# A change to a kernel

A Trainium2 kernel in Tile. Each change is traced through the code before it is run; then its result is given, and at the end why.

## The inputs

From the reference program:

~~~python
D_MODEL = 2048
BATCH = 1
SEQ = 256
DEPTH = 1
CHUNK = 64
Q_BLOCK = 128
CONV_WIDTH = D_MODEL // 2
ATTN_WIDTH = D_MODEL - CONV_WIDTH
CONV_KERNEL = 31
N_HEADS = 8
V_HEAD_DIM = ATTN_WIDTH // N_HEADS
QK_HEAD_DIM = V_HEAD_DIM // 2
D_FF = 5632
N_MOD = 9
IN_WIDTH = 2 * CONV_WIDTH + 3 * ATTN_WIDTH
EPS = 1e-6
NEG_INF = -1e30
kernel_name = 'hybrid_conformer_diffattn_macaron_block'
_drawn_inputs = setup_inputs
def setup_inputs(seed: int = 0) -> dict:
    key = jax.random.key(seed)
    ks = jax.random.split(key, 26)
    f32 = jnp.float32
    D, L = D_MODEL, DEPTH
    def nrm(k, shape, std):
        return jax.random.normal(k, shape, f32) * std
    return {
        'x': nrm(ks[0], (BATCH, SEQ, D), 1.0),
        'c': nrm(ks[1], (BATCH, D), 1.0),
        'w_ada': nrm(ks[2], (L, D, N_MOD * D), 0.5 * D ** -0.5),
        'b_ada': nrm(ks[3], (L, N_MOD * D), 0.01),
        'g_pre': 1.0 + nrm(ks[4], (L, 3, D), 0.02),
        'g_post': 1.0 + nrm(ks[5], (L, 3, D), 0.02),
        'w_ffn1_gate': nrm(ks[6], (L, D, D_FF), D ** -0.5),
        'w_ffn1_up': nrm(ks[7], (L, D, D_FF), D ** -0.5),
        'w_ffn1_down': nrm(ks[8], (L, D_FF, D), D_FF ** -0.5),
        'w_in': nrm(ks[9], (L, D, IN_WIDTH), D ** -0.5),
        'b_in_conv': nrm(ks[10], (L, 2 * CONV_WIDTH), 0.02),
        'w_dw': nrm(ks[11], (L, CONV_KERNEL, CONV_WIDTH), CONV_KERNEL ** -0.5),
        'b_dw': nrm(ks[12], (L, CONV_WIDTH), 0.02),
        'conv_ln_g': 1.0 + nrm(ks[13], (L, CONV_WIDTH), 0.02),
        'conv_ln_b': nrm(ks[14], (L, CONV_WIDTH), 0.02),
        'lam_q1': nrm(ks[15], (L, QK_HEAD_DIM), 0.1),
        'lam_k1': nrm(ks[16], (L, QK_HEAD_DIM), 0.1),
        'lam_q2': nrm(ks[17], (L, QK_HEAD_DIM), 0.1),
        'lam_k2': nrm(ks[18], (L, QK_HEAD_DIM), 0.1),
        'subln_g': 1.0 + nrm(ks[19], (L, V_HEAD_DIM), 0.02),
        'w_out': nrm(ks[20], (L, CONV_WIDTH + ATTN_WIDTH, D), (CONV_WIDTH + ATTN_WIDTH) ** -0.5),
        'w_ffn2_gate': nrm(ks[21], (L, D, D_FF), D ** -0.5),
        'w_ffn2_up': nrm(ks[22], (L, D, D_FF), D ** -0.5),
        'w_ffn2_down': nrm(ks[23], (L, D_FF, D), D_FF ** -0.5),
    }
def setup_inputs(seed=0):
    import zlib
    import numpy as np
    out = dict(_drawn_inputs(seed))
    spreads = {}
    factors = {'b_ada': 3.969,
     'g_pre': 6.218,
     'g_post': 7.78,
     'b_in_conv': 22.445,
     'b_dw': 8.0,
     'conv_ln_g': 36.788,
     'conv_ln_b': 37.711,
     'lam_q1': 4.996,
     'lam_k1': 6.773,
     'lam_q2': 5.318,
     'lam_k2': 8.0,
     'subln_g': 34.344}
    for name, (base, spread) in spreads.items():
        noise = np.random.default_rng([zlib.crc32(name.encode()), seed]).standard_normal(out[name].shape)
        drawn = base * np.exp(spread * noise) if base else spread * noise
        out[name] = __import__('jax').numpy.asarray(drawn.astype(out[name].dtype))
    for name, factor in factors.items():
        out[name] = (out[name] * factor).astype(out[name].dtype)
    return out
~~~

## The kernel

This version passes the check below.

~~~python
import math
from contextlib import ExitStack
import concourse.bass as bass
import concourse.tile as tile
from concourse import mybir
from concourse.masks import make_identity
from concourse._compat import with_exitstack
F32 = mybir.dt.float32
F32R = mybir.dt.float32r
AF = mybir.ActivationFunctionType
ALU = mybir.AluOpType
AX = mybir.AxisListType
PSUM = bass.MemoryType.PSUM
P = 128
D = 2048
S = 256
NT = S // P
NK = D // P
DFF = 5632
NFF = DFF // P
CW = 1024
NC_ = CW // P
KW = 31
NH = 8
DH = 64
EPS = 1e-6
NEG = -1e30
LAM_INIT = 0.8 - 0.6 * math.exp(-0.3 * 0)
SCALE = DH ** -0.5
NMOD = 9
C_C = 0
C_BADA = C_C + NK
C_GPRE = C_BADA + NMOD * NK
C_GPOST = C_GPRE + 3 * NK
C_BIN = C_GPOST + 3 * NK
C_WDW = C_BIN + 2 * NC_
C_BDW = C_WDW + NC_ * KW
C_LNG = C_BDW + NC_
C_LNB = C_LNG + NC_
C_SUB = C_LNB + NC_
C_END = C_SUB + 1
FF_GROUPS = [(0, 12), (12, 24), (24, 36), (36, 44)]
NF = (7, 2, 2)
EVERY1 = 1.4
TAPS = 3
@with_exitstack
def block_kernel(ctx: ExitStack, tc: tile.TileContext, x, cols, lamv, wada,
                 wk1, wg1, wu1, wd1, wkc, wqk, wv, wo, wk2, wg2, wu2, wd2, out):
    nc = tc.nc
    pool = lambda name, bufs, **k: ctx.enter_context(tc.tile_pool(name=name, bufs=bufs, **k))
    cp = pool("const", 1)
    rawp = pool("raw", 5)
    hip = pool("hi", 5)
    lop = pool("lo", 5)
    bp = pool("big", 36)
    tp = pool("tmp", 6)
    sp = pool("small", 4)
    vpp = pool("vpad", 8)
    ps = pool("ps", 8, space=PSUM)
    n_name = [0]
    def nm(s):
        n_name[0] += 1
        return f"{s}_{n_name[0]}"
    def bank():
        return ps.tile([P, 512], F32, tag="ps", name=nm("ps"))
    def big(dt=F32):
        return bp.tile([P, 512], dt, tag="big", name=nm("big"))
    def tmp(dt=F32):
        return tp.tile([P, 512], dt, tag="tmp", name=nm("tmp"))
    def small(n, tag):
        return sp.tile([P, n], F32, tag=tag, name=nm(tag))
    par = cp.tile([P, C_END], F32, tag="par", name="par")
    nc.sync.dma_start(par, cols)
    xt = [cp.tile([P, D], F32, tag=f"x{t}", name=f"x{t}") for t in range(NT)]
    for u in range(2):
        for t in range(NT):
            cs = slice(u * 1024, (u + 1) * 1024)
            nc.sync.dma_start(xt[t][:, cs], x[t * P:(t + 1) * P, cs])
    ident = cp.tile([P, P], F32, tag="ident", name="ident")
    make_identity(nc, ident)
    zero = cp.tile([P, 512], F32R, tag="zero", name="zero")
    nc.vector.memset(zero.bitcast(F32), 0.0)
    csil = cp.tile([P, NK], F32, tag="csil", name="csil")
    nc.scalar.activation(csil, par[:, C_C:C_C + NK], AF.Silu)
    crow = cp.tile([P, D], F32, tag="crow", name="crow")
    gs = cp.tile([P, 3 * NK], F32, tag="gs", name="gs")
    sh = cp.tile([P, 3 * NK], F32, tag="sh", name="sh")
    gt = cp.tile([P, 3 * NK], F32, tag="gt", name="gt")
    def rows_of(col4):
        b = bank()
        for j in range(4):
            nc.tensor.transpose(b[:, j * P:(j + 1) * P], col4[:, j:j + 1].broadcast_to([P, P]), ident)
        return b
    for u in range(4):
        nc.vector.tensor_copy(crow[:, u * 512:(u + 1) * 512], rows_of(csil[:, u * 4:(u + 1) * 4]))
    fill = []
    n_fill = [0]
    def load(src, w=2048):
        raw = rawp.tile([P, 2048], F32, tag="raw", name=nm("raw"))
        nc.sync.dma_start(raw[:, :w], src)
        return raw
    def split(raw, half, w=1024):
        r = raw[:, half * w:(half + 1) * w]
        hi = hip.tile([P, 1024], F32R, tag="hi", name=nm("hi"))
        nc.scalar.copy(hi[:, :w], r)
        lo = lop.tile([P, 1024], F32R, tag="lo", name=nm("lo"))
        ins = nc.vector.tensor_tensor(out=lo[:, :w], in0=r, in1=hi[:, :w].bitcast(F32), op=ALU.subtract)
        if fill:
            with tc.issue_after(ins.ins):
                for f in fill[:n_fill[0]]:
                    f()
            del fill[:n_fill[0]]
        return hi, lo
    def split_act(v, w=512):
        hi = big(F32R)
        nc.scalar.copy(hi[:, :w], v[:, :w])
        lo = big(F32R)
        nc.vector.tensor_tensor(out=lo[:, :w], in0=v[:, :w], in1=hi[:, :w].bitcast(F32),
                                op=ALU.subtract)
        return hi, lo
    def ada_chunk(m, kt):
        raw = load(wada[m * NK + kt])
        acc = small(1, "acc")
        nc.vector.scalar_tensor_tensor(out=raw, in0=raw, scalar=1.0, in1=crow, op0=ALU.mult, op1=ALU.mult,
                                       accum_out=acc)
        l, kind = divmod(m, 3)
        c0 = l * NK + kt
        bias = par[:, C_BADA + m * NK + kt:C_BADA + m * NK + kt + 1]
        if kind == 0:
            nc.vector.tensor_tensor(out=sh[:, c0:c0 + 1], in0=acc, in1=bias, op=ALU.add)
        else:
            dst, g = (gs, C_GPRE) if kind == 1 else (gt, C_GPOST)
            if kind == 1:
                nc.vector.tensor_scalar(out=acc, in0=acc, scalar1=1.0, scalar2=None, op0=ALU.add)
            nc.vector.scalar_tensor_tensor(out=dst[:, c0:c0 + 1], in0=acc, scalar=bias,
                                           in1=par[:, g + c0:g + c0 + 1], op0=ALU.add, op1=ALU.mult)
    def ada_list(ms):
        for m in ms:
            for kt in range(NK):
                ada_chunk(m, kt)
                yield
    def rsqrt_of(ss, n, width, mul):
        red = small(width, f"rs{width}")
        nc.vector.reduce_sum(red, ss, axis=AX.X)
        return rsqrt_tail(red, n, width, mul)
    def rsqrt_tail(red, n, width, mul):
        k = 1.0 / (mul * mul)
        nc.vector.tensor_scalar(out=red, in0=red, scalar1=k / n, scalar2=k * EPS,
                                op0=ALU.mult, op1=ALU.add)
        sq = small(width, f"sq{width}")
        nc.scalar.activation(sq, red, AF.Sqrt)
        r = small(width, f"ri{width}")
        nc.vector.reciprocal(r, sq)
        return r
    def pre_norm(l, xn, h, kt):
        b = bank()
        for t in range(NT):
            src = xn[t][kt // 4]
            o = (kt % 4) * P
            nc.tensor.transpose(b[:, t * P:(t + 1) * P], src[:, o:o + P], ident)
        v = tmp()
        c = l * NK + kt
        nc.vector.tensor_scalar(out=v[:, :S], in0=b[:, :S], scalar1=gs[:, c:c + 1], scalar2=sh[:, c:c + 1],
                                op0=ALU.mult, op1=ALU.add)
        if kt % 2 == 0:
            h.append((big(F32R), big(F32R)))
        hi, lo = h[-1]
        cs = slice((kt % 2) * S, (kt % 2 + 1) * S)
        nc.scalar.copy(hi[:, cs], v[:, :S])
        nc.vector.tensor_tensor(out=lo[:, cs], in0=v[:, :S], in1=hi[:, cs].bitcast(F32), op=ALU.subtract)
    def scaled(src, r):
        xn = []
        for t in range(NT):
            row = []
            for u in range(4):
                b = big()
                nc.vector.tensor_scalar(out=b, in0=src[t][:, u * 512:(u + 1) * 512],
                                        scalar1=r[:, t:t + 1], scalar2=None, op0=ALU.mult)
                row.append(b)
            xn.append(row)
        return xn
    def sums_of_x():
        ss = small(NT * 4, "ssx").rearrange("p (t u) -> p t u", u=4)
        for t in range(NT):
            for u in range(4):
                j = tmp()
                nc.scalar.activation(j, xt[t][:, u * 512:(u + 1) * 512], AF.Square,
                                     accum_out=ss[:, t, u:u + 1])
        return ss
    def mm3(o, a, b, first, last):
        (ah, al), (bh, bl) = a, b
        nc.tensor.matmul(o, ah, bh, start=first, stop=False)
        nc.tensor.matmul(o, ah, bl, start=False, stop=False)
        nc.tensor.matmul(o, al, bh, start=False, stop=last)
    def s_tiles(srcs, h):
        raws = [load(s) for s in srcs]
        banks = [bank() for _ in srcs]
        for half in range(2):
            parts = [split(r, half) for r in raws]
            for k8 in range(8):
                kt = half * 8 + k8
                hh, hl = h[kt // 2]
                cs = slice((kt % 2) * S, (kt % 2 + 1) * S)
                for (wh, wl), b in zip(parts, banks):
                    ws = slice(k8 * P, (k8 + 1) * P)
                    mm3(b[:, :S], (wh[:, ws], wl[:, ws]), (hh[:, cs], hl[:, cs]), kt == 0, kt == NK - 1)
        return banks
    class Front:
        def __init__(self, w, h, n):
            self.w, self.h, self.n = w, h, n
            self.per = 2048 // (2 * n * P)
            self.banks = [bank() for _ in range(n)]
            for b in self.banks:
                nc.tensor.matmul(b, zero[:, :P], zero, start=True, stop=False)
        def step(self, kt):
            n, per = self.n, self.per
            if kt % per == 0:
                self.raw = load(self.w[kt // per], per * 2 * n * P)
            hh, hl = self.h[kt // 2]
            cs = slice((kt % 2) * S, (kt % 2 + 1) * S)
            w = max(n * P, 1024) if per > 1 else n * P
            for half in range(2):
                o = (kt % per) * 2 * n * P + half * n * P
                if o % w == 0:
                    self.wh, self.wl = split(self.raw, o // w, w)
                for j in range(n):
                    ws = slice(o % w + j * P, o % w + (j + 1) * P)
                    b = self.banks[j][:, half * S:(half + 1) * S]
                    nc.tensor.matmul(b, self.wh[:, ws], hh[:, cs], start=False, stop=False)
                    nc.tensor.matmul(b, self.wh[:, ws], hl[:, cs], start=False, stop=False)
                    nc.tensor.matmul(b, self.wl[:, ws], hh[:, cs], start=False,
                                     stop=half == 1 and kt == NK - 1)
        def tiles(self, j):
            b = self.banks[j]
            return b[:, :S], b[:, S:]
    def m_unit(srcs, acts):
        banks = [bank() for _ in range(NT)]
        n = len(acts)
        for ci, s in enumerate(srcs):
            raw = load(s)
            for half in range(2):
                wh, wl = split(raw, half)
                for j in range(2):
                    k = ci * 4 + half * 2 + j
                    ah, al, o = acts[k]
                    ws = slice(j * 512, (j + 1) * 512)
                    for t in range(NT):
                        cs = slice(o + t * P, o + (t + 1) * P)
                        mm3(banks[t], (ah[:, cs], al[:, cs]), (wh[:, ws], wl[:, ws]), k == 0, k == n - 1)
        return banks
    def m_evac(g, n_g, u, banks, y, l, ss):
        for t in range(NT):
            if g == 0:
                y[t][u] = big()
                nc.scalar.copy(y[t][u], banks[t])
            else:
                nc.vector.tensor_tensor(out=y[t][u], in0=banks[t], in1=y[t][u], op=ALU.add)
            if g == n_g - 1:
                j = tmp()
                nc.scalar.activation(j, y[t][u], AF.Square, accum_out=ss[:, t, u:u + 1])
        if g == n_g - 1:
            gb = rows_of(gt[:, l * NK + 4 * u:l * NK + 4 * (u + 1)])
            for t in range(NT):
                nc.vector.tensor_tensor(out=y[t][u], in0=y[t][u], in1=gb, op=ALU.mult)
    def residual(y, ss, mul, final=False):
        ry = rsqrt_of(ss, D, NT, mul)
        ssx = small(NT * 4, "ssx").rearrange("p (t u) -> p t u", u=4)
        for u in range(4):
            for t in range(NT):
                xs = xt[t][:, u * 512:(u + 1) * 512]
                o = tmp() if final else xs
                nc.vector.scalar_tensor_tensor(out=o, in0=y[t][u], scalar=ry[:, t:t + 1], in1=xs,
                                               op0=ALU.mult, op1=ALU.add)
                if final:
                    nc.sync.dma_start(out[t * P:(t + 1) * P, u * 512:(u + 1) * 512], o)
                else:
                    j = tmp()
                    nc.scalar.activation(j, xs, AF.Square, accum_out=ssx[:, t, u:u + 1])
        return ssx
    def ffn(l, h, front, wg, wu, wd, bg, every):
        y = [[None] * 4 for _ in range(NT)]
        ss = small(NT * 4, "ssy").rearrange("p (t u) -> p t u", u=4)
        n = 0
        for gi, (f0, f1) in enumerate(FF_GROUPS):
            acts = []
            for f in range(f0, f1):
                if f % 2 == 0:
                    mh, ml = big(F32R), big(F32R)
                if f < NF[l]:
                    bgt, bup = front.tiles(f)
                else:
                    bgt = s_tiles([wg[f]], h)[0]
                    bup = s_tiles([wu[f]], h)[0]
                    n += 2
                o = (f % 2) * S
                sg = tmp()
                nc.scalar.activation(sg[:, :S], bgt[:, :S], AF.Silu)
                v = tmp()
                nc.vector.tensor_tensor(out=v[:, :S], in0=bup[:, :S], in1=sg[:, :S], op=ALU.mult)
                nc.scalar.copy(mh[:, o:o + S], v[:, :S])
                nc.vector.tensor_tensor(out=ml[:, o:o + S], in0=v[:, :S], in1=mh[:, o:o + S].bitcast(F32),
                                        op=ALU.subtract)
                acts.append((mh, ml, o))
                while bg is not None and n >= every:
                    n -= every
                    next(bg, None)
            for u in range(4):
                banks = m_unit([wd[c, u] for c in range(f0 // 4, f1 // 4)], acts)
                m_evac(gi, len(FF_GROUPS), u, banks, y, l, ss)
                n += (f1 - f0) // 4
                while bg is not None and n >= every:
                    n -= every
                    next(bg, None)
        return y, ss
    def ffn_phase(l, xn, wk, wg, wu, wd, bg, every):
        h = []
        if l:
            for kt in range(NK):
                pre_norm(l, xn, h, kt)
        front = Front(wk, h, NF[l])
        for kt in range(NK):
            if not l:
                ada_chunk(1, kt)
                ada_chunk(0, kt)
                pre_norm(l, xn, h, kt)
            front.step(kt)
        return ffn(l, h, front, wg, wu, wd, bg, every)
    rx = rsqrt_of(sums_of_x(), D, NT, 1.0)
    bg = ada_list((2, 3, 4, 6, 7, 5))
    y, ss = ffn_phase(0, scaled(xt, rx), wk1, wg1, wu1, wd1, bg, EVERY1)
    ssx = residual(y, ss, 0.5)
    lv = cp.tile([P, 4, DH], F32, tag="lv", name="lv")
    nc.sync.dma_start(lv.rearrange("p a b -> p (a b)"), lamv.partition_broadcast(P))
    onesc = cp.tile([P, P], F32, tag="onesc", name="onesc")
    nc.gpsimd.memset(onesc, 1.0 / CW)
    dist = cp.tile([P, 3 * P], F32, tag="dist", name="dist")
    nc.gpsimd.iota(dist[:, 0:P], pattern=[[-1, P]], base=0, channel_multiplier=1,
                   allow_small_or_imprecise_dtypes=True)
    nc.gpsimd.iota(dist[:, P:3 * P], pattern=[[-1, 2 * P]], base=P, channel_multiplier=1,
                   allow_small_or_imprecise_dtypes=True)
    nc.scalar.activation(dist, dist, AF.Abs)
    nlam = cp.tile([P, 1], F32, tag="nlam", name="nlam")
    lprod = cp.tile([P, 2, DH], F32, tag="lprod", name="lprod")
    lred = cp.tile([P, 2], F32, tag="lred", name="lred")
    nc.vector.tensor_tensor(out=lprod, in0=lv[:, 0::2, :], in1=lv[:, 1::2, :], op=ALU.mult)
    nc.vector.reduce_sum(lred, lprod, axis=AX.X)
    nc.scalar.activation(lred, lred, AF.Exp)
    nc.vector.tensor_tensor(out=nlam, in0=lred[:, 1:2], in1=lred[:, 0:1], op=ALU.subtract)
    nc.vector.tensor_scalar(out=nlam, in0=nlam, scalar1=-LAM_INIT, scalar2=None, op0=ALU.add)
    rx = rsqrt_of(ssx, D, NT, 1.0)
    xn = scaled(xt, rx)
    h = []
    for kt in range(NK):
        pre_norm(1, xn, h, kt)
    front = Front(wkc, h, NF[1])
    for kt in range(NK):
        front.step(kt)
    co = [big() for _ in range(NC_ // 2)]
    cot = lambda c: co[c // 2][:, (c % 2) * S:(c % 2 + 1) * S]
    vps = []
    def tap(c, j):
        w = par[:, C_WDW + c * KW + j:C_WDW + c * KW + j + 1]
        if j == 0:
            nc.vector.tensor_scalar(out=cot(c), in0=vps[c][:, 0:S], scalar1=w,
                                    scalar2=par[:, C_BDW + c:C_BDW + c + 1], op0=ALU.mult, op1=ALU.add)
        else:
            nc.vector.scalar_tensor_tensor(out=cot(c), in0=vps[c][:, j:j + S], scalar=w, in1=cot(c),
                                           op0=ALU.mult, op1=ALU.add)
    n_fill[0] = TAPS
    for c in range(NC_):
        if c < NF[1]:
            ba, bgg = front.tiles(c)
        else:
            ba = s_tiles([wqk[c - NF[1]]], h)[0]
            bgg = s_tiles([wqk[NC_ - 2 * NF[1] + c]], h)[0]
        sg = tmp()
        nc.scalar.activation(sg[:, :S], bgg[:, :S], AF.Sigmoid,
                             bias=par[:, C_BIN + NC_ + c:C_BIN + NC_ + c + 1])
        vp = vpp.tile([P, S + KW - 1], F32, tag="vp", name=nm("vp"))
        nc.gpsimd.memset(vp[:, 0:KW - 1], 0.0)
        nc.vector.scalar_tensor_tensor(out=vp[:, KW - 1:], in0=ba[:, :S],
                                       scalar=par[:, C_BIN + c:C_BIN + c + 1], in1=sg[:, :S],
                                       op0=ALU.add, op1=ALU.mult)
        vps.append(vp)
        if c % 2:
            fill += [lambda c=c_, j=j: tap(c, j) for j in range(KW) for c_ in (c - 1, c)]
    aTs = []
    qk = {}
    for hd in range(NH):
        next(bg, None)
        next(bg, None)
        if hd % 2 == 0:
            q2, k2 = big(), big()
        o = (hd % 2) * S
        bq = s_tiles([wqk[2 * (NC_ - NF[1]) + hd]], h)[0]
        nc.scalar.copy(q2[:, o:o + S], bq[:, :S])
        bk = s_tiles([wqk[2 * (NC_ - NF[1]) + NH + hd]], h)[0]
        nc.scalar.copy(k2[:, o:o + S], bk[:, :S])
        slope = 2.0 ** (-8.0 * (hd + 1.0) / NH)
        bT = None
        aT = big()
        a_s = []
        for qt in range(NT):
            nk = P * (qt + 1)
            dd = dist[:, 0:P] if qt == 0 else dist[:, P:3 * P]
            p = tmp().rearrange("p (m k) -> p m k", m=2)
            for m in range(2):
                b = bank()
                pr = slice(m * DH, (m + 1) * DH)
                nc.tensor.matmul(b[:, :nk], q2[pr, o + qt * P:o + (qt + 1) * P], k2[pr, o:o + nk],
                                 start=True, stop=True)
                nc.vector.scalar_tensor_tensor(out=p[:, m, :nk], in0=dd, scalar=-slope / SCALE,
                                               in1=b[:, :nk], op0=ALU.mult, op1=ALU.add)
            nc.gpsimd.memset(p[0:64, :, nk - 64:nk], NEG)
            mx = small(2, "mx")
            nc.vector.reduce_max(mx, p[:, :, :nk], axis=AX.X)
            nc.vector.tensor_scalar(out=mx, in0=mx, scalar1=-SCALE, scalar2=None, op0=ALU.mult)
            sm = small(2, "sm")
            for m in range(2):
                nc.scalar.activation(p[:, m, :nk], p[:, m, :nk], AF.Exp, bias=mx[:, m:m + 1],
                                     scale=SCALE, accum_out=sm[:, m:m + 1])
            nc.vector.reciprocal(sm, sm)
            nc.vector.tensor_scalar(out=p[:, 1, :nk], in0=p[:, 1, :nk], scalar1=sm[:, 1:2],
                                    scalar2=nlam, op0=ALU.mult, op1=ALU.mult)
            nc.vector.scalar_tensor_tensor(out=p[:, 0, :nk], in0=p[:, 0, :nk], scalar=sm[:, 0:1],
                                           in1=p[:, 1, :nk], op0=ALU.mult, op1=ALU.add)
            a_s.append(p)
        bT = bank()
        for n, (qt, kt) in enumerate(((0, 0), (1, 0), (1, 1))):
            nc.tensor.transpose(bT[:, n * P:(n + 1) * P], a_s[qt][:, 0, kt * P:(kt + 1) * P], ident)
        nc.scalar.copy(aT[:, :3 * P], bT[:, :3 * P])
        aTs.append(aT)
    v = [[None] * 2 for _ in range(NT)]
    hacts = [(h[kt // 2][0], h[kt // 2][1], (kt % 2) * S) for kt in range(NK)]
    for u in range(2):
        banks = m_unit([wv[kq, u] for kq in range(4)], hacts)
        for t in range(NT):
            v[t][u] = big()
            nc.scalar.copy(v[t][u], banks[t])
    y = [[None] * 4 for _ in range(NT)]
    ss = small(NT * 4, "ssy").rearrange("p (t u) -> p t u", u=4)
    acts = []
    for hp in range(NH // 2):
        bo = bank()
        for j in range(2):
            hd = 2 * hp + j
            vs = lambda t: v[t][hd // 4][:, (hd % 4) * P:(hd % 4 + 1) * P]
            nc.tensor.matmul(bo[:, j * S:j * S + P], aTs[hd][:, 0:P], vs(0), start=True, stop=True)
            nc.tensor.matmul(bo[:, j * S + P:(j + 1) * S], aTs[hd][:, P:2 * P], vs(0), start=True, stop=False)
            nc.tensor.matmul(bo[:, j * S + P:(j + 1) * S], aTs[hd][:, 2 * P:3 * P], vs(1), start=False, stop=True)
        o = tmp()
        nc.scalar.activation(o, bo, AF.Square)
        red = small(4, "rs4")
        nc.vector.reduce_sum(red, o.rearrange("p (a b) -> p a b", b=P), axis=AX.X)
        r = rsqrt_tail(red, P, 4, 1.0)
        on = tmp()
        nc.vector.tensor_tensor(out=on.rearrange("p (a b) -> p a b", b=P),
                                in0=bo.rearrange("p (a b) -> p a b", b=P),
                                in1=r.rearrange("p (a b) -> p a b", b=1).broadcast_to([P, 4, P]), op=ALU.mult)
        b2 = bank()
        for n in range(4):
            nc.tensor.transpose(b2[:, n * P:(n + 1) * P], on[:, n * P:(n + 1) * P], ident)
        ya = tmp()
        nc.vector.tensor_scalar(out=ya, in0=b2, scalar1=par[:, C_SUB:C_SUB + 1], scalar2=1.0 - LAM_INIT,
                                op0=ALU.mult, op1=ALU.mult)
        yh, yl = split_act(ya)
        acts += [(yh, yl, 0), (yh, yl, S)]
    for u in range(4):
        banks = m_unit([wo[2 + kq, u] for kq in range(2)], acts)
        m_evac(0, 2, u, banks, y, 1, ss)
    for _ in bg:
        pass
    for f in fill:
        f()
    fill.clear()
    def channel_mean(tiles):
        acc = tmp()
        nc.vector.tensor_tensor(out=acc, in0=tiles[0], in1=tiles[1], op=ALU.add)
        for i in range(2, len(tiles)):
            nc.vector.tensor_tensor(out=acc, in0=acc, in1=tiles[i], op=ALU.add)
        b = bank()
        nc.tensor.matmul(b[:, :S], onesc, acc[:, 0:S], start=True, stop=False)
        nc.tensor.matmul(b[:, :S], onesc, acc[:, S:2 * S], start=False, stop=True)
        return b
    mu = channel_mean(co)
    var_acc = tmp()
    for i, t_ in enumerate(co):
        for j in range(2):
            nc.vector.tensor_tensor(out=t_[:, j * S:(j + 1) * S], in0=t_[:, j * S:(j + 1) * S],
                                    in1=mu[:, :S], op=ALU.subtract)
        if i == 0:
            nc.scalar.activation(var_acc, t_, AF.Square)
        else:
            q = tmp()
            nc.scalar.activation(q, t_, AF.Square)
            nc.vector.tensor_tensor(out=var_acc, in0=var_acc, in1=q, op=ALU.add)
    vb = bank()
    nc.tensor.matmul(vb[:, :S], onesc, var_acc[:, 0:S], start=True, stop=False)
    nc.tensor.matmul(vb[:, :S], onesc, var_acc[:, S:2 * S], start=False, stop=True)
    rln = tmp()
    nc.vector.tensor_scalar(out=rln[:, :S], in0=vb[:, :S], scalar1=EPS, scalar2=None, op0=ALU.add)
    nc.scalar.activation(rln[:, S:2 * S], rln[:, :S], AF.Sqrt)
    nc.vector.reciprocal(rln[:, :S], rln[:, S:2 * S])
    acts = []
    for i, t_ in enumerate(co):
        for j in range(2):
            c = 2 * i + j
            v = t_[:, j * S:(j + 1) * S]
            nc.vector.scalar_tensor_tensor(out=v, in0=v, scalar=par[:, C_LNG + c:C_LNG + c + 1],
                                           in1=rln[:, :S], op0=ALU.mult, op1=ALU.mult)
            nc.scalar.activation(v, v, AF.Silu, bias=par[:, C_LNB + c:C_LNB + c + 1])
        yh, yl = split_act(t_)
        acts += [(yh, yl, 0), (yh, yl, S)]
    for u in range(4):
        banks = m_unit([wo[kq, u] for kq in range(2)], acts)
        m_evac(1, 2, u, banks, y, 1, ss)
    ssx = residual(y, ss, 1.0)
    rx = rsqrt_of(ssx, D, NT, 1.0)
    y, ss = ffn_phase(2, scaled(xt, rx), wk2, wg2, wu2, wd2, ada_list((8,)), 6)
    residual(y, ss, 0.5, final=True)
def _layout(i):
    import numpy as np
    c = np.ascontiguousarray
    col = lambda a: a.reshape(-1, P).T
    w_ada = i["w_ada"][0]
    b_ada = i["b_ada"][0]
    wdw = i["w_dw"][0].reshape(KW, NC_, P).transpose(2, 1, 0).reshape(P, NC_ * KW)
    cols = np.concatenate(
        [col(i["c"][0]), col(b_ada), col(i["g_pre"][0]), col(i["g_post"][0]), col(i["b_in_conv"][0]), wdw,
         col(i["b_dw"][0]), col(i["conv_ln_g"][0]), col(i["conv_ln_b"][0]), col(i["subln_g"][0])], axis=1)
    lamv = np.concatenate([i["lam_q1"][0], i["lam_k1"][0], i["lam_q2"][0], i["lam_k2"][0]])
    s_blocks = lambda w: c(w.reshape(NK, P, -1, P).transpose(2, 1, 0, 3)).reshape(-1, P, 2048)
    m_blocks = lambda w: c(w.reshape(-1, 4, P, w.shape[1] // 512, 512).transpose(0, 3, 2, 1, 4)).reshape(
        -1, w.shape[1] // 512, P, 2048)
    def front(a, b, n):
        per = 2048 // (2 * n * P)
        w = np.concatenate([a[:, :n * P], b[:, :n * P]], axis=1)
        return c(w.reshape(NK // per, per, P, 2 * n * P).transpose(0, 2, 1, 3)).reshape(NK // per, P, -1)
    w_in = i["w_in"][0]
    return {
        "x": c(i["x"][0]),
        "cols": c(cols),
        "lamv": c(lamv),
        "wada": c(w_ada.T).reshape(NMOD * NK, P, D),
        "wk1": front(i["w_ffn1_gate"][0], i["w_ffn1_up"][0], NF[0]),
        "wg1": s_blocks(i["w_ffn1_gate"][0]),
        "wu1": s_blocks(i["w_ffn1_up"][0]),
        "wd1": m_blocks(i["w_ffn1_down"][0]),
        "wkc": front(w_in[:, :CW], w_in[:, CW:2 * CW], NF[1]),
        "wqk": s_blocks(np.concatenate([w_in[:, NF[1] * P:CW], w_in[:, CW + NF[1] * P:4 * CW]], axis=1)),
        "wv": m_blocks(w_in[:, 4 * CW:]),
        "wo": m_blocks(i["w_out"][0]),
        "wk2": front(i["w_ffn2_gate"][0], i["w_ffn2_up"][0], NF[2]),
        "wg2": s_blocks(i["w_ffn2_gate"][0]),
        "wu2": s_blocks(i["w_ffn2_up"][0]),
        "wd2": m_blocks(i["w_ffn2_down"][0]),
    }
def kernel(**inputs):
    import numpy as np
    import concourse.bacc as bacc
    from concourse.bass_utils import run_bass_kernel_spmd
    nc = bacc.Bacc("TRN2", target_bir_lowering=False, num_devices=1)
    arrays, args = {}, []
    for name, a in _layout({k: np.asarray(v) for k, v in inputs.items()}).items():
        arrays[f"in_{name}"] = a
        args.append(nc.dram_tensor(f"in_{name}", a.shape, mybir.dt.from_np(a.dtype), kind="ExternalInput").ap())
    args.append(nc.dram_tensor("out_0", (S, D), F32, kind="ExternalOutput").ap())
    with tile.TileContext(nc) as tc:
        block_kernel(tc, *args)
    r = run_bass_kernel_spmd(nc, [arrays], core_ids=[0])
    return r.results[0]["out_0"].reshape(1, S, D)
~~~

## The check

Each version is built for the chip and then run in the instruction-level simulator with its race detector on. The run must end, and the outputs must be finite and agree with the reference within bounds. A version can fail by a data race, a semaphore race, a deadlock, NaN or inf, wrong values, a read of memory that it has not written, or a refusal by the build. The simulator fills memory that was never written with NaN and refuses most reads of bytes that still belong to an earlier tile. Tile gives a tile its slot at its first write; tiles of one tag take their slots in the order in which the code first writes them, while other ready work may be reordered; a deadlock over slots is found when the kernel is built.

## Change 1, to the kernel above

~~~diff
--- before.py
+++ after.py
@@ -187,11 +187,15 @@
                 nc.scalar.activation(j, xt[t][:, u * 512:(u + 1) * 512], AF.Square,
                                      accum_out=ss[:, t, u:u + 1])
         return ss
+    last_mm = [None]
     def mm3(o, a, b, first, last):
         (ah, al), (bh, bl) = a, b
         nc.tensor.matmul(o, ah, bh, start=first, stop=False)
         nc.tensor.matmul(o, ah, bl, start=False, stop=False)
-        nc.tensor.matmul(o, al, bh, start=False, stop=last)
+        last_mm[0] = nc.tensor.matmul(o, al, bh, start=False, stop=last)
+    def behind(f, *a):
+        with tc.issue_after(last_mm[0].ins):
+            f(*a)
     def s_tiles(srcs, h):
         raws = [load(s) for s in srcs]
         banks = [bank() for _ in srcs]
@@ -233,10 +237,12 @@
         def tiles(self, j):
             b = self.banks[j]
             return b[:, :S], b[:, S:]
-    def m_unit(srcs, acts):
+    def m_unit(srcs, acts, hooks={}):
         banks = [bank() for _ in range(NT)]
-        n = len(acts)
+        n = 4 * len(srcs)
         for ci, s in enumerate(srcs):
+            if ci in hooks:
+                hooks[ci]()
             raw = load(s)
             for half in range(2):
                 wh, wl = split(raw, half)
@@ -384,92 +390,119 @@
         vps.append(vp)
         if c % 2:
             fill += [lambda c=c_, j=j: tap(c, j) for j in range(KW) for c_ in (c - 1, c)]
-    aTs = []
-    qk = {}
+    w_q, w_k = wqk[2 * (NC_ - NF[1]):], wqk[2 * (NC_ - NF[1]) + NH:]
+    qk, prob, aTs = {}, {}, {}
+    den = cp.tile([P, NH * NT], F32, tag="den", name="den")
+    def project(w, hd, i):
+        if (hd // 2, i) not in qk:
+            qk[hd // 2, i] = big()
+        o = (hd % 2) * S
+        nc.scalar.copy(qk[hd // 2, i][:, o:o + S], s_tiles([w[hd]], h)[0][:, :S])
+    def softmax(hd):
+        q2, k2 = qk[hd // 2, 0], qk[hd // 2, 1]
+        o = (hd % 2) * S
+        slope = 2.0 ** (-8.0 * (hd + 1.0) / NH)
+        for qt in range(NT):
+            nk = P * (qt + 1)
+            dd = dist[:, 0:P] if qt == 0 else dist[:, P:3 * P]
+            b = bank()
+            for m in range(2):
+                pr = slice(m * DH, (m + 1) * DH)
+                nc.tensor.matmul(b[:, m * nk:(m + 1) * nk], q2[pr, o + qt * P:o + (qt + 1) * P],
+                                 k2[pr, o:o + nk], start=True, stop=True)
+            p = big()[:, :2 * nk].rearrange("p (m k) -> p m k", m=2)
+            nc.vector.scalar_tensor_tensor(
+                out=p, in0=dd.rearrange("p (m k) -> p m k", m=1).broadcast_to([P, 2, nk]),
+                scalar=-slope / SCALE, in1=b[:, :2 * nk].rearrange("p (m k) -> p m k", m=2),
+                op0=ALU.mult, op1=ALU.add)
+            nc.gpsimd.memset(p[0:64, :, nk - 64:nk], NEG)
+            mx = small(2, "mx")
+            nc.vector.reduce_max(mx, p, axis=AX.X)
+            nc.vector.tensor_scalar(out=mx, in0=mx, scalar1=-SCALE, scalar2=None, op0=ALU.mult)
+            d0 = den[:, hd * NT + qt:hd * NT + qt + 1]
+            d1 = small(1, "sm")
+            nc.scalar.activation(p[:, 0], p[:, 0], AF.Exp, bias=mx[:, 0:1], scale=SCALE, accum_out=d0)
+            nc.scalar.activation(p[:, 1], p[:, 1], AF.Exp, bias=mx[:, 1:2], scale=SCALE, accum_out=d1)
+            f = small(1, "sf")
+            nc.vector.reciprocal(f, d1)
+            nc.vector.tensor_scalar(out=f, in0=f, scalar1=nlam, scalar2=d0, op0=ALU.mult, op1=ALU.mult)
+            nc.vector.scalar_tensor_tensor(out=p[:, 0], in0=p[:, 1], scalar=f, in1=p[:, 0],
+                                           op0=ALU.mult, op1=ALU.add)
+            prob[hd, qt] = p
+    def flip(hd):
+        b = bank()
+        for n, (qt, kt) in enumerate(((0, 0), (1, 0), (1, 1))):
+            nc.tensor.transpose(b[:, n * P:(n + 1) * P], prob[hd, qt][:, 0, kt * P:(kt + 1) * P], ident)
+        aTs[hd] = big()
+        nc.scalar.copy(aTs[hd][:, :3 * P], b[:, :3 * P])
+    v = {}
+    heads = {}
+    acts = []
+    def values(u, hooks):
+        hacts = [(h[kt // 2][0], h[kt // 2][1], (kt % 2) * S) for kt in range(NK)]
+        banks = m_unit([wv[kq, u] for kq in range(4)], hacts, hooks)
+        for t in range(NT):
+            v[t, u] = big()
+            nc.scalar.copy(v[t, u], banks[t])
+    def mix_values(u):
+        bs = []
+        sq = small(8, "rs8")
+        for hp in (0, 1):
+            bo = bank()
+            for j in range(2):
+                e = 2 * hp + j
+                a = aTs[4 * u + e]
+                vs = lambda t: v[t, u][:, e * P:(e + 1) * P]
+                nc.tensor.matmul(bo[:, j * S:j * S + P], a[:, 0:P], vs(0), start=True, stop=True)
+                nc.tensor.matmul(bo[:, j * S + P:(j + 1) * S], a[:, P:2 * P], vs(0), start=True, stop=False)
+                nc.tensor.matmul(bo[:, j * S + P:(j + 1) * S], a[:, 2 * P:3 * P], vs(1), start=False, stop=True)
+            o = tmp()
+            nc.scalar.activation(o, bo, AF.Square)
+            nc.vector.reduce_sum(sq[:, 4 * hp:4 * hp + 4], o.rearrange("p (a b) -> p a b", b=P), axis=AX.X)
+            bs.append(bo)
+        rd = small(8, "rd8")
+        nc.vector.reciprocal(rd, den[:, 8 * u:8 * (u + 1)])
+        nc.vector.tensor_tensor(out=sq, in0=sq, in1=rd, op=ALU.mult)
+        nc.vector.tensor_tensor(out=sq, in0=sq, in1=rd, op=ALU.mult)
+        r = rsqrt_tail(sq, P, 8, 1.0)
+        nc.vector.tensor_tensor(out=r, in0=r, in1=rd, op=ALU.mult)
+        for hp in (0, 1):
+            on = tmp()
+            nc.vector.tensor_tensor(
+                out=on.rearrange("p (a b) -> p a b", b=P), in0=bs[hp].rearrange("p (a b) -> p a b", b=P),
+                in1=r[:, 4 * hp:4 * hp + 4].rearrange("p (a b) -> p a b", b=1).broadcast_to([P, 4, P]),
+                op=ALU.mult)
+            heads[u, hp] = on
+    def head_acts(u):
+        for hp in (0, 1):
+            b = bank()
+            for n in range(4):
+                nc.tensor.transpose(b[:, n * P:(n + 1) * P], heads[u, hp][:, n * P:(n + 1) * P], ident)
+            ya = tmp()
+            nc.vector.tensor_scalar(out=ya, in0=b, scalar1=par[:, C_SUB:C_SUB + 1], scalar2=1.0 - LAM_INIT,
+                                    op0=ALU.mult, op1=ALU.mult)
+            yh, yl = split_act(ya)
+            acts.extend([(yh, yl, 0), (yh, yl, S)])
     for hd in range(NH):
         next(bg, None)
         next(bg, None)
-        if hd % 2 == 0:
-            q2, k2 = big(), big()
-        o = (hd % 2) * S
-        bq = s_tiles([wqk[2 * (NC_ - NF[1]) + hd]], h)[0]
-        nc.scalar.copy(q2[:, o:o + S], bq[:, :S])
-        bk = s_tiles([wqk[2 * (NC_ - NF[1]) + NH + hd]], h)[0]
-        nc.scalar.copy(k2[:, o:o + S], bk[:, :S])
-        slope = 2.0 ** (-8.0 * (hd + 1.0) / NH)
-        bT = None
-        aT = big()
-        a_s = []
-        for qt in range(NT):
-            nk = P * (qt + 1)
-            dd = dist[:, 0:P] if qt == 0 else dist[:, P:3 * P]
-            p = tmp().rearrange("p (m k) -> p m k", m=2)
-            for m in range(2):
-                b = bank()
-                pr = slice(m * DH, (m + 1) * DH)
-                nc.tensor.matmul(b[:, :nk], q2[pr, o + qt * P:o + (qt + 1) * P], k2[pr, o:o + nk],
-                                 start=True, stop=True)
-                nc.vector.scalar_tensor_tensor(out=p[:, m, :nk], in0=dd, scalar=-slope / SCALE,
-                                               in1=b[:, :nk], op0=ALU.mult, op1=ALU.add)
-            nc.gpsimd.memset(p[0:64, :, nk - 64:nk], NEG)
-            mx = small(2, "mx")
-            nc.vector.reduce_max(mx, p[:, :, :nk], axis=AX.X)
-            nc.vector.tensor_scalar(out=mx, in0=mx, scalar1=-SCALE, scalar2=None, op0=ALU.mult)
-            sm = small(2, "sm")
-            for m in range(2):
-                nc.scalar.activation(p[:, m, :nk], p[:, m, :nk], AF.Exp, bias=mx[:, m:m + 1],
-                                     scale=SCALE, accum_out=sm[:, m:m + 1])
-            nc.vector.reciprocal(sm, sm)
-            nc.vector.tensor_scalar(out=p[:, 1, :nk], in0=p[:, 1, :nk], scalar1=sm[:, 1:2],
-                                    scalar2=nlam, op0=ALU.mult, op1=ALU.mult)
-            nc.vector.scalar_tensor_tensor(out=p[:, 0, :nk], in0=p[:, 0, :nk], scalar=sm[:, 0:1],
-                                           in1=p[:, 1, :nk], op0=ALU.mult, op1=ALU.add)
-            a_s.append(p)
-        bT = bank()
-        for n, (qt, kt) in enumerate(((0, 0), (1, 0), (1, 1))):
-            nc.tensor.transpose(bT[:, n * P:(n + 1) * P], a_s[qt][:, 0, kt * P:(kt + 1) * P], ident)
-        nc.scalar.copy(aT[:, :3 * P], bT[:, :3 * P])
-        aTs.append(aT)
-    v = [[None] * 2 for _ in range(NT)]
-    hacts = [(h[kt // 2][0], h[kt // 2][1], (kt % 2) * S) for kt in range(NK)]
-    for u in range(2):
-        banks = m_unit([wv[kq, u] for kq in range(4)], hacts)
-        for t in range(NT):
-            v[t][u] = big()
-            nc.scalar.copy(v[t][u], banks[t])
+        project(w_q, hd, 0)
+        if hd >= 1:
+            behind(softmax, hd - 1)
+        if hd >= 2:
+            behind(flip, hd - 2)
+        project(w_k, hd, 1)
+    for _ in bg:
+        pass
+    values(0, {1: lambda: behind(softmax, NH - 1), 2: lambda: behind(flip, NH - 2)})
+    values(1, {0: lambda: behind(flip, NH - 1), 2: lambda: behind(mix_values, 0)})
+    behind(mix_values, 1)
+    behind(head_acts, 0)
     y = [[None] * 4 for _ in range(NT)]
     ss = small(NT * 4, "ssy").rearrange("p (t u) -> p t u", u=4)
-    acts = []
-    for hp in range(NH // 2):
-        bo = bank()
-        for j in range(2):
-            hd = 2 * hp + j
-            vs = lambda t: v[t][hd // 4][:, (hd % 4) * P:(hd % 4 + 1) * P]
-            nc.tensor.matmul(bo[:, j * S:j * S + P], aTs[hd][:, 0:P], vs(0), start=True, stop=True)
-            nc.tensor.matmul(bo[:, j * S + P:(j + 1) * S], aTs[hd][:, P:2 * P], vs(0), start=True, stop=False)
-            nc.tensor.matmul(bo[:, j * S + P:(j + 1) * S], aTs[hd][:, 2 * P:3 * P], vs(1), start=False, stop=True)
-        o = tmp()
-        nc.scalar.activation(o, bo, AF.Square)
-        red = small(4, "rs4")
-        nc.vector.reduce_sum(red, o.rearrange("p (a b) -> p a b", b=P), axis=AX.X)
-        r = rsqrt_tail(red, P, 4, 1.0)
-        on = tmp()
-        nc.vector.tensor_tensor(out=on.rearrange("p (a b) -> p a b", b=P),
-                                in0=bo.rearrange("p (a b) -> p a b", b=P),
-                                in1=r.rearrange("p (a b) -> p a b", b=1).broadcast_to([P, 4, P]), op=ALU.mult)
-        b2 = bank()
-        for n in range(4):
-            nc.tensor.transpose(b2[:, n * P:(n + 1) * P], on[:, n * P:(n + 1) * P], ident)
-        ya = tmp()
-        nc.vector.tensor_scalar(out=ya, in0=b2, scalar1=par[:, C_SUB:C_SUB + 1], scalar2=1.0 - LAM_INIT,
-                                op0=ALU.mult, op1=ALU.mult)
-        yh, yl = split_act(ya)
-        acts += [(yh, yl, 0), (yh, yl, S)]
     for u in range(4):
-        banks = m_unit([wo[2 + kq, u] for kq in range(2)], acts)
+        banks = m_unit([wo[2 + kq, u] for kq in range(2)], acts, {1: lambda: behind(head_acts, 1)} if u == 0 else {})
         m_evac(0, 2, u, banks, y, 1, ss)
-    for _ in bg:
-        pass
     for f in fill:
         f()
     fill.clear()
~~~

### Trace

1. Hunks in order.
- `mm3` stores its third matmul in `last_mm`; `behind` wraps a call in `tc.issue_after`, adding queue-order edges only.
- `m_unit` takes `hooks`, run before chunk `ci`; `n = 4 * len(srcs)`.
- Attention is split into `project`, `softmax`, `flip`, `values`, `mix_values`, `head_acts`. New: `den` [128,16], small tags "sf", "rs8", "rd8", "sq8", "ri8"; `p` moves from "tmp" to "big"; both score matmuls of one `qt` go into one "ps" tile; normalisation by the first denominator is deferred.
- The head loop is pipelined, `for _ in bg` moves up, `head_acts(1)` runs as a hook.

2. `n`: FFN groups have 12 or 8 acts and 3 or 2 sources, giving 12 or 8. `wv` has 4 sources for 16 acts, `wo` 2 for 8. For `u == 0` chunk 0 reads `acts[0..3]`, made by `behind(head_acts, 0)`; the hook at `ci == 1` appends `acts[4..7]` before k = 4. The stop flag still falls on k = 7.

3. The score matmuls. Before the change `b = bank()` stood inside `for m in range(2)`, one bank per m. Now:
`b = bank()` above the loop, then
`nc.tensor.matmul(b[:, m * nk:(m + 1) * nk], q2[pr, ...], k2[pr, o:o + nk], start=True, stop=True)` with `pr = slice(m * DH, (m + 1) * DH)`.
- hd 0, qt 0: nk = 128. m = 0 reads partitions 0:64, writes columns 0:128; m = 1 reads partitions 64:128, writes columns 128:256.
- qt 1: nk = 256; columns 0:256 and 256:512, so the 512-column bank holds both.
- hd 7 repeats this with o = 256.
Does the second `start=True` spoil the first result? The Trainium skill, "PSUM — Partial Sum Buffer", states that `first_mm` clears written-bits and leaves data. Both groups are single matmuls, nothing accumulates later, so columns 0:nk survive.

4. Do the two writes collide in the bank? K = 64 for each. The Trainium skill, "TensorE: Matmul & The Clock Gate", states that the row tile comes from the operands' start partition and that matmuls in distinct row groups run concurrently, starting a few ns apart. Here m = 0 is at row 0 and m = 1 at row 64. Both outputs have M = 128, so both cover all four quadrants of the same bank. The Trainium skill, "PSUM — Partial Sum Buffer", states that different row tiles may not access one bank at the same time, that software must synchronise them, and that two such writes raise the collision error; disjoint columns do not help.
What orders the pair? They are adjacent on the TensorE queue with nothing between. Their bytes are disjoint. Tile gives two TensorE instructions in one bank queue order only. `behind` adds a NoSync edge from each to the last `mm3` matmul, not a semaphore between the two. In-order start and end still lets them overlap. m = 1's inputs are the same `q2`, `k2` tiles as m = 0's, already written, so no wait delays it. The removed per-m `bank()` was what kept them apart. The conflict first occurs at `behind(softmax, 0)` in trip hd = 1 and recurs 16 times.

5. Order of producers. Trip hd: `project(w_q, hd, 0)`, `softmax(hd-1)`, `flip(hd-2)`, `project(w_k, hd, 1)`. `softmax(hd-1)` needs k of hd-1, written at the end of the previous trip. For hd-1 = 0 it reads columns 0:256 of `qk[0,0]`, `qk[0,1]`; both are written. `softmax(7)` runs in `values(0)` at ci 1, `flip(6)` at ci 2, `flip(7)` in `values(1)` at ci 0. `mix_values(0)` at ci 2 of `values(1)` needs `v[t,0]` (end of `values(0)`), `aTs[0..3]`, `den[:, 0:8]`; all precede it. `mix_values(1)` follows `values(1)` and reads `den[:, 8:16]`, filled by `softmax(4..7)`. `last_mm[0]` is set by the first FFN. Every read has its writer earlier in the code.

6. `p` is `big()[:, :2*nk]` viewed [128,2,nk], fully written by the `scalar_tensor_tensor`, whose only PSUM tensor input is `b`; `dd` is an SBUF broadcast with a zero step. `reduce_max(mx, p)` reads only written columns. The GpSimd memset targets SBUF. `flip` reads `prob[0,0][:, 0, 0:128]` and `prob[0,1][:, 0, 0:256]`, inside the views.

7. Arithmetic. f = nlam·d0/d1, p0 = e0 + f·e1 = d0·(e0/d0 + nlam·e1/d1), the old value times d0. In `bo`, block a = 2j + qt, so `sq` column 4hp + 2j + qt; `den` column hd·2 + qt = 8u + 4hp + 2j + qt. These match. `sq·rd·rd` is the normalised sum of squares, `r·rd` removes d0 from `on`. d0 lies between 1 and 256, so nothing overflows. `tensor_scalar` takes two fp32 pointer scalars, `nlam` and `d0`, of one dtype.

8. "big" slots, 36. Standing: `h` 16, `co` 4, total 20; the first FFN's `y` and `xn` have no readers left. Trip 7 in code order: `aTs[0..4]` 5, `qk` pair 3 two, q and k of pair 3 still needed, `prob[5]` 2, `prob[6]` 2, then `aTs[5]`: 20 + 6 + 2 + 4 = 32 at most, with pair 2 freed after `softmax(5)`. In `values(0)`: `prob[7]` adds 2, `aTs[6]` 1, `prob[5]` gone: 20 + 7 + 2 + 4 = 33, then `qk` and `prob[6]` free, `v[t,0]` adds 2: 31. `values(1)`: `aTs[7]`, minus `prob[7]`, then `v[t,1]`: at most 32. After it `h` frees 16. The peak stays under 36.

9. "tmp" slots, 6. `mix_values(0)`: two `o`, short-lived, two `on` held until `head_acts(0)`. `mix_values(1)`: two `o`, each freed by its reduce, two `on` held: 4 held. `head_acts(0)`: each `ya` is freed by `split_act`, and `heads[0,*]` free. `head_acts(1)` runs inside the first `wo` unit before `m_evac`. At most 6 live, and no holder depends on a later write.

10. "ps" banks, 8. Worst case inside `values(1)`: 2 accumulators plus 2 `bo`; `mix_values(0)` releases `bo` after the `on` writes, which need only DVE and ACT work. The hooks' `start=True` matmuls go to other tiles, so the open accumulators keep their bits. `for _ in bg` moved up only finishes `gt` earlier; `ada_list` has 96 chunks and `gt` for l = 1 is complete before any `m_evac` reads it. New SBUF is 64 B for `den` and a few small tags.

11. Weighing. Indices, arithmetic, slots and write-before-read all close. The one fault left is step 4: two TensorE writes from row tiles 0 and 64 into one bank, all quadrants, with no semaphore between them, present in every `softmax` call on any schedule. The forecast is a PSUM bank conflict, reported as a race, first at head 0, qt 0.

Verdict before the run: it fails with a data race (chance of passing: 12 in 100).

### Result

The version failed with a data race.

~~~text
PsumBankConflict: PSUM bank conflict (core 0): PE WRITE(ps_1454_9536) and the earlier PE WRITE(ps_1454_9536) both use PSUM bank 7, partitions 0-31, and nothing orders them: the earlier instruction is PE instruction #6298 and engine PE is only synchronized with PE instructions through #6249. PSUM collision: two Tensor Engine matmuls from different row tiles (stationary operands at SBUF partitions 0 and 64, tiling mode 64x128) write the same PSUM bank quadrant (partitions 0-127 and 0-127) without ordering. The PE array runs different row tiles of one tiling mode concurrently; on trn2 this is NRT error 1004 (PSUM_COLLISION) at 4 or more fp32 columns per matmul and silently wrong sums at 1-2 columns.
Prior Instruction I-9537 :  PE Matmult wait:S[Activation_49]>=477 out=[dt.float32@ps_1454_9536_set:[[512, 128], [1, 128]]] in=[dt.float32@big_1437_9393_set:[[512, 64], [1, 128]], dt.float32@big_1430_9326_set:[[512, 64], [1, 128]]] start_tensor_calc=True stop_tensor_calc=True tile_size=(64, 128) tile_position=(0, 0) 
Current Instruction I-9538 :  PE Matmult out=[dt.float32@ps_1454_9536_set+128:[[512, 128], [1, 128]]] in=[dt.float32@big_1437_9393_set+32768:[[512, 64], [1, 128]], dt.float32@big_1430_9326_set+32768:[[512, 64], [1, 128]]] start_tensor_calc=True stop_tensor_calc=True tile_size=(64, 128) tile_position=(64, 0)  update:S[PE_49]+=2
~~~

## Trying a fix

Step 4 found this: I-9537 at tile_position (0, 0) and I-9538 at (64, 0) are m = 0 and m = 1 of head 0, qt 0, both in ps_1454_9536, bank 7. Each m needs its own `bank()` tile and its own vector read. No other printed place pairs row tiles.

~~~diff
--- before.py
+++ after.py
@@ -406,14 +406,12 @@
             nk = P * (qt + 1)
             dd = dist[:, 0:P] if qt == 0 else dist[:, P:3 * P]
-            b = bank()
+            p = big()[:, :2 * nk].rearrange("p (m k) -> p m k", m=2)
             for m in range(2):
+                b = bank()
                 pr = slice(m * DH, (m + 1) * DH)
-                nc.tensor.matmul(b[:, m * nk:(m + 1) * nk], q2[pr, o + qt * P:o + (qt + 1) * P],
+                nc.tensor.matmul(b[:, :nk], q2[pr, o + qt * P:o + (qt + 1) * P],
                                  k2[pr, o:o + nk], start=True, stop=True)
-            p = big()[:, :2 * nk].rearrange("p (m k) -> p m k", m=2)
-            nc.vector.scalar_tensor_tensor(
-                out=p, in0=dd.rearrange("p (m k) -> p m k", m=1).broadcast_to([P, 2, nk]),
-                scalar=-slope / SCALE, in1=b[:, :2 * nk].rearrange("p (m k) -> p m k", m=2),
-                op0=ALU.mult, op1=ALU.add)
+                nc.vector.scalar_tensor_tensor(out=p[:, m], in0=dd, scalar=-slope / SCALE,
+                                               in1=b[:, :nk], op0=ALU.mult, op1=ALU.add)
             nc.gpsimd.memset(p[0:64, :, nk - 64:nk], NEG)
             mx = small(2, "mx")
~~~

Two live "ps" tiles never share a bank, and a reused slot waits for its vector read, so the row tiles at 0 and 64 no longer meet. The two writes of `p` cover all 2 * nk columns before the memset. One `qt` now wants two of 8 banks beside at most two accumulators in `values(0)`, which leaves room. The run stopped at head 0, so a later fault in values could still show, though steps 5 to 10 close. Chance of passing: 89 in 100.

The patched version passed the check.

The run confirms that one `bank()` tile per m removes the collision and that slots, order and values hold in the simulator; the patched version was not run on a chip. The patch cures the fault and gives up the shared score tile and the single vector instruction per `qt`. "head 0" in both texts is inferred: the message names no head. "steps 5 to 10 close" is false: step 8 miscounts one total and step 10 misstates what moving the `bg` loop does.

## Why change 1 failed

The deciding rule comes from the Trainium skill, "PSUM — Partial Sum Buffer": different row tiles may not write one bank quadrant at the same time unless software orders them, and disjoint columns do not help. Before the change `b = bank()` stood inside the m loop, one tile per row tile. A chip would be harmed: the message gives error 1004 at 4 or more fp32 columns, and these matmuls write 128 and 256.

The trace in hindsight. Step 4 decided it, from the geometry of step 3. Head 0 is likely, since `softmax(0)` comes first in the code. Step 4's "recurs 16 times" is one too many: 8 heads with two `qt` each give 16 pairs in all, so 15 follow the first. Another count is false: step 8, `values(0)`, "`prob[5]` gone: 20 + 7 + 2 + 4 = 33". At `flip(6)` `qk` pair 3 has had its last reader in `softmax(7)`, so the sum is 20 + 7 + 4 = 31; at `softmax(7)` it is 20 + 6 + 2 + 4 = 32. The limit of 36 holds. Step 10 is also wrong that moving `for _ in bg` up finishes `gt` earlier: the first `ffn` raises `n` by 74 + 44 = 118 and so draws 84 of the 96 chunks at `EVERY1 = 1.4`, the head loop's `next(bg, None)` calls take the last 12, and the moved loop finds nothing left in either place. The pass of the patched version settles the slot doubts of steps 8 to 10 and bears out the arithmetic of step 7 within the check's bounds.

To carry over. When a change packs several matmuls into one PSUM tile, compare the start partitions of their operands: matmuls with K below 128 whose operands start in different row groups are different row tiles. Where they are in one tiling mode and their outputs would meet in one bank and quadrant, whatever columns they write, give each row tile its own PSUM tile or put a real ordering between the writes; queue order alone is not one.
